# A change to a kernel

A Trainium2 kernel in Tile. Each change is traced through the code before it is run; then its result is given, and at the end why.

## The reference

~~~python
import jax, jax.numpy as jnp
from jax import lax
import numpy as np
D_MODEL = 1024
BATCH = 1
SEQ = 2048
DEPTH = 1
CHUNK = 64
EXPAND = 2
E_A = EXPAND * D_MODEL // 2
E_B = EXPAND * D_MODEL // 2
A_GROUPS = 8
A_BLOCK = 128
B_GROUPS = 8
CONV_WIDTH = 31
PLE_DIM = 256
NORM_EPS = 1e-6
LN_EPS = 1e-5
N_IN = 3 * E_A + 3 * E_B + 2 * D_MODEL
SPLIT_IDX = [E_A, 2 * E_A, 3 * E_A, 3 * E_A + E_B, 3 * E_A + 2 * E_B,
             3 * E_A + 3 * E_B, 3 * E_A + 3 * E_B + D_MODEL]
kernel_name = "hybrid_gmlp_conformer_gated_trunk"
def _rmsnorm(x, g):
    xf = x.astype(jnp.float32)
    y = xf * lax.rsqrt(jnp.mean(xf * xf, axis=-1, keepdims=True) + NORM_EPS)
    return (y * g.astype(jnp.float32)).astype(x.dtype)
def _normalize(x):
    xf = x.astype(jnp.float32)
    mu = jnp.mean(xf, axis=-1, keepdims=True)
    var = jnp.mean(jnp.square(xf - mu), axis=-1, keepdims=True)
    return (xf - mu) * lax.rsqrt(var + LN_EPS)
def _chunk_causal_mask():
    c = jnp.arange(A_BLOCK) // CHUNK
    return c[:, None] >= c[None, :]
def _spatial_gating_branch(u, v, z, ln_g, ln_b, ws, bs):
    b_, s_, _ = v.shape
    v = (_normalize(v) * ln_g.astype(jnp.float32) + ln_b.astype(jnp.float32)).astype(u.dtype)
    ws = jnp.where(_chunk_causal_mask()[None], ws, jnp.zeros_like(ws))
    vb = v.reshape(b_, s_ // A_BLOCK, A_BLOCK, A_GROUPS, E_A // A_GROUPS)
    mixed = jnp.einsum('gij,bnjgc->bnigc', ws, vb) + bs.T[:, :, None]
    mixed = mixed.reshape(b_, s_, E_A)
    return u * mixed * jax.nn.silu(z)
def _conformer_conv_branch(a, a_gate, z, conv_w, conv_b, gn_g, gn_b):
    h = a * jax.nn.sigmoid(a_gate)
    h = lax.conv_general_dilated(
        h, conv_w[:, None, :].astype(h.dtype), window_strides=(1,),
        padding=[(CONV_WIDTH - 1, 0)], dimension_numbers=('NWC', 'WIO', 'NWC'),
        feature_group_count=E_B) + conv_b
    b_, s_, _ = h.shape
    hn = _normalize(h.reshape(b_, s_, B_GROUPS, E_B // B_GROUPS)).reshape(b_, s_, E_B)
    hn = (hn * gn_g.astype(jnp.float32) + gn_b.astype(jnp.float32)).astype(a.dtype)
    return jax.nn.silu(hn) * jax.nn.silu(z)
def setup_inputs(seed: int = 0) -> dict:
    key = jax.random.key(seed)
    ks = jax.random.split(key, 20)
    f32 = jnp.float32
    nrm = lambda k, shape, scale: jax.random.normal(k, shape, f32) * scale
    return {
        "x": nrm(ks[0], (BATCH, SEQ, D_MODEL), 1.0),
        "p": nrm(ks[1], (DEPTH, BATCH, SEQ, PLE_DIM), 1.0),
        "norm_g": 1.0 + nrm(ks[2], (DEPTH, D_MODEL), 0.05),
        "w_in": nrm(ks[3], (DEPTH, D_MODEL, N_IN), D_MODEL ** -0.5),
        "b_in": nrm(ks[4], (DEPTH, N_IN), 0.02),
        "a_ln_g": 1.0 + nrm(ks[5], (DEPTH, E_A), 0.05),
        "a_ln_b": nrm(ks[6], (DEPTH, E_A), 0.02),
        "a_ws": nrm(ks[7], (DEPTH, A_GROUPS, A_BLOCK, A_BLOCK), A_BLOCK ** -0.5),
        "a_bs": 1.0 + nrm(ks[8], (DEPTH, A_GROUPS, A_BLOCK), 0.1),
        "b_conv_w": nrm(ks[9], (DEPTH, CONV_WIDTH, E_B), CONV_WIDTH ** -0.5),
        "b_conv_b": nrm(ks[10], (DEPTH, E_B), 0.02),
        "b_gn_g": 1.0 + nrm(ks[11], (DEPTH, E_B), 0.05),
        "b_gn_b": nrm(ks[12], (DEPTH, E_B), 0.02),
        "w_pa": nrm(ks[13], (DEPTH, E_A, D_MODEL), E_A ** -0.5),
        "w_pb": nrm(ks[14], (DEPTH, E_B, D_MODEL), E_B ** -0.5),
        "w_out": nrm(ks[15], (DEPTH, D_MODEL, D_MODEL), D_MODEL ** -0.5),
        "ple_norm_g": 1.0 + nrm(ks[16], (DEPTH, D_MODEL), 0.05),
        "w_ple_gate": nrm(ks[17], (DEPTH, D_MODEL, D_MODEL), D_MODEL ** -0.5),
        "w_ple": nrm(ks[18], (DEPTH, PLE_DIM, D_MODEL), PLE_DIM ** -0.5),
        "final_g": 1.0 + nrm(ks[19], (D_MODEL,), 0.05),
    }
def reference(x, p, norm_g, w_in, b_in, a_ln_g, a_ln_b, a_ws, a_bs, b_conv_w, b_conv_b,
              b_gn_g, b_gn_b, w_pa, w_pb, w_out, ple_norm_g, w_ple_gate, w_ple, final_g):
    for i in range(DEPTH):
        h = _rmsnorm(x, norm_g[i])
        proj = jnp.einsum('bsd,dn->bsn', h, w_in[i]) + b_in[i]
        u, v, za, ab, ab_gate, zb, g_a, g_b = jnp.split(proj, SPLIT_IDX, axis=-1)
        y_a = _spatial_gating_branch(jax.nn.gelu(u), jax.nn.gelu(v), za,
                                     a_ln_g[i], a_ln_b[i], a_ws[i], a_bs[i])
        y_b = _conformer_conv_branch(ab, ab_gate, zb, b_conv_w[i], b_conv_b[i],
                                     b_gn_g[i], b_gn_b[i])
        merged = (jax.nn.sigmoid(g_a) * jnp.einsum('bse,ed->bsd', y_a, w_pa[i])
                  + jax.nn.sigmoid(g_b) * jnp.einsum('bse,ed->bsd', y_b, w_pb[i]))
        x = x + jnp.einsum('bsd,de->bse', merged, w_out[i])
        ple_gate = jax.nn.sigmoid(jnp.einsum('bsd,de->bse', _rmsnorm(x, ple_norm_g[i]), w_ple_gate[i]))
        x = x + ple_gate * jnp.einsum('bsk,kd->bsd', p[i], w_ple[i])
    return _rmsnorm(x, final_g)
_drawn_inputs = setup_inputs
def setup_inputs(seed=0):
    import zlib
    import numpy as np
    out = dict(_drawn_inputs(seed))
    spreads = {}
    factors = {'b_in': 5.833,
     'a_ln_g': 6.916,
     'a_ln_b': 31.952,
     'a_bs': 3.316,
     'b_conv_b': 8.0,
     'b_gn_g': 5.645,
     'b_gn_b': 26.707,
     'ple_norm_g': 25.757}
    for name, (base, spread) in spreads.items():
        noise = np.random.default_rng([zlib.crc32(name.encode()), seed]).standard_normal(out[name].shape)
        drawn = base * np.exp(spread * noise) if base else spread * noise
        out[name] = __import__('jax').numpy.asarray(drawn.astype(out[name].dtype))
    for name, factor in factors.items():
        out[name] = (out[name] * factor).astype(out[name].dtype)
    return out
~~~

## The kernel

This version passes the check below. Parts that the changes do not touch are left out, as marked.

~~~python
from contextlib import ExitStack
import concourse.bass as bass
import concourse.tile as tile
from concourse import mybir
from concourse._compat import with_exitstack
F32 = mybir.dt.float32
F32R = mybir.dt.float32r
AF = mybir.ActivationFunctionType
ALU = mybir.AluOpType
PSUM = bass.MemoryType.PSUM
P = 128
S = 2048
D = 1024
KT = D // P
TAPS = 31
HALO = TAPS - 1
PLE_K = 2
T = 512
NB = S // T
NT = T // P
RMS_EPS = 1e-6
LN_EPS = 1e-5
LATENCY, SAME = 130.0, {"dve": 60.0, "act": 60.0}
TABLE, DMA_NS, DMA_RATE = 1283.0, 2000.0, 360.0
WINDOW, GRACE, SWITCH = 300, 50.0, 100
# ... lines 26 to 35 stand in the diff
    def __init__(self, tc):
        self.tc = tc
        self.ops = []
        self.seen = {}
        self.rings = {}
        self.far = set()
        self.lag = 0
        self.rank = []
    def add(self, engine, ns, ins, out, *ins_, also=(), table=None):
        me, wait, tiles = len(self.ops), set(), set()
        aps = [(a, False) for a in ins_ if hasattr(a, "offset")] + [(a, True) for a in (out, *also)]
        for a, writes in aps:
            if a.space not in (bass.MemoryType.SB, PSUM) and a.name not in self.far:
                continue
            row = a.ap[0][0]
            first = a.offset % row
            last = first + sum(step * (n - 1) for step, n in a.ap[1:])
            past = self.seen.get(a.name)
            if past is None:
                past = self.seen[a.name] = []
                t = a.tensor
                self.rings.setdefault(t.tag, (t.tag_meta.bufs, []))[1].append(a.name)
            tiles.add(a.name)
            whole = a.space == PSUM
            over = [op for f, l, op, w in past if (w or writes) and (whole or (f <= last and first <= l))]
            wait.update(over)
            if writes:
                past[:] = [p for p in past if not (first <= p[0] and p[1] <= last)]
            past.append((first, last, me, writes))
        wait.discard(me)
        self.ops.append((engine, ns, ins, wait, tiles, table))
        self.rank.append(me + self.lag)
    def fix_order(self):
        ops, seq = self.ops, self.schedule()
        last = {}
        for i in seq:
            engine, many = ops[i][0], ops[i][2]
            for ins in many if isinstance(many, list) else [many]:
# ... lines 74 to 76 left out
                if engine != "dma":
                    last[engine] = ins.ins.name
    def schedule(self):
# ... lines 80 to 82 left out
        users = [[] for _ in range(n)]
# ... lines 84 to 104 left out
        def slot(i):
            at = 0.0
            for t in ops[i][4]:
# ... lines 108 to 114 left out
                if k >= bufs:
                    if len(freed[tag]) <= k - bufs:
                        return None
                    at = max(at, sorted(freed[tag])[k - bufs])
            return at
        while len(order) < n:
# ... lines 121 to 123 left out
            for e, c in cand.items():
                picks = []
                for i in c:
                    if rank[i] > rank[by_rank[oldest]] + WINDOW:
                        continue
                    at = slot(i)
# ... lines 130 to 156 left out
            for u in users[i]:
                same = ops[u][0] == e
# ... lines 159 to 166 left out
        self.tok = slice(s * W, (s + 1) * W)
        self.gu, self.sz, self.sg, self.hc = {}, {}, {}, {}
class Block:
    def __init__(self, i):
        self.i, self.s, self.h = i, i // 2, slice(i % 2 * T, i % 2 * T + T)
        self.tok = slice(i * T, (i + 1) * T)
        self.r = None
@with_exitstack
def hybrid_trunk_kernel(
    ctx, tc, x, xT, pT, w_s, w_v, w_pa, w_pb, w_out, w_pg, w_ple, wsT, bs, vecs, b_in, b_v, conv_w, consts, outT
):
    nc = tc.nc
    pe = nc.tensor
    cst = ctx.enter_context(tc.tile_pool(name="cst", bufs=1))
# ... lines 181 to 184 left out
    def tt(out, a, b, op):
        plan.add("dve", out.free_size() / 0.96 + 100, nc.vector.tensor_tensor(out, a, b, op), out, a, b)
    def stt(out, a, s, b, op0, op1):
        ins = nc.vector.scalar_tensor_tensor(out, a, s, b, op0, op1)
        plan.add("dve", out.free_size() / 0.96 + 140, ins, out, a, s, b)
    def ts(out, a, s0, s1, op0, op1=ALU.bypass):
        ins = nc.vector.tensor_scalar(out, a, s0, s1, op0, op1)
        plan.add("dve", out.free_size() / (0.96 if a.space == PSUM else 1.92) + 140, ins, out, a, s0, s1)
    def ac(out, a, func, **kw):
        both = func == AF.Ln
        load = [nc.scalar.preload_act_table_set("natural_log_exp_and_others")] if both else []
        ins = nc.scalar.copy(out, a) if func == AF.Copy and not kw else nc.scalar.activation(out, a, func, **kw)
        table = None if func in (AF.Copy, AF.Identity, AF.Square) else AF.Ln if func == AF.Exp else func
        ns = out.free_size() / 1.2 + 110 + 93 * sum(not isinstance(v, float) for v in kw.values())
        extra = [kw["accum_out"]] if "accum_out" in kw else []
        plan.add("act", ns, load + [ins], out, a, kw.get("bias"), kw.get("scale"), also=extra, table=table)
    def mm(out, lhsT, rhs, start, stop, **kw):
        n = rhs.free_size() / 2.4
        ns = 4 * n + 9 if rhs.dtype == F32 else n + 13.5
        plan.add("pe", ns, pe.matmul(out, lhsT=lhsT, rhs=rhs, start=start, stop=stop, **kw), out, lhsT, rhs)
    def words(a):
        return a.bitcast(F32) if a.dtype == F32R else a
    def dma(out, a):
        ns = 4 * P * out.free_size() / DMA_RATE
        plan.add("dma", ns, nc.sync.dma_start(words(out), words(a)), out, a)
    def memset(out, value):
        plan.add("dve", out.free_size() / 1.92 + 129, nc.vector.memset(out, value), out)
    def ring(tag, shape, dt=F32):
        return sb.tile([P, *shape], dt, name=tag, tag=tag, bufs=BUFS[tag])
    def work(dt=F32):
        return ring("a", [T], dt)
    def slots(n, dt=F32R):
        two = [[ring("B", [KT // 2, T], dt) for _ in range(2)] for _ in range(n)]
        return [[t[k // 4][:, k % 4, :] for k in range(KT)] for t in two]
    def psum(tag="ps", bufs=6):
        return psp.tile([P, T], F32, name=tag, tag=tag, bufs=bufs)
    def dram(name, shape):
# ... lines 222 to 229 stand in the diff
        ps = psum()
        mm(ps, zero[:, :P], zero, True, True)
# ... lines 232 to 242 stand in the diff
    centre, o128 = conr[:, 0, :], conr[:, 1, :]
    bi = cst.tile([P, 64], F32, name="bi")
    ws = cst.tile([P, KT, P], F32, name="ws")
    bt = cst.tile([P, KT, P], F32, name="bt")
    cw = cst.tile([P, KT, TAPS], F32, name="cw")
    shapes = {"xs": [3, 2 * NT], "bst": [2 * NT, 2, 6], "mv": [2 * NT, 2], "vs": [3, 2 * NT]}
    small = {k: cst.tile([P, *v], F32, name=k) for k, v in shapes.items()}
    def load_constants():
# ... lines 251 to 256 stand in the diff
        ac(conr, con2, AF.Copy)
        dma(bi, b_in)
        dma(cw, conv_w)
    def setup_mixer():
        dma(ws, wsT)
        dma(bt, bs.partition_broadcast(P))
# ... lines 263 to 285 stand in the diff
            got = []
            for i in range(7):
                w = ring("w", [2, KT // 2, P], F32R)
                dma(w, kept_w[pair, i])
                got.append(w)
            return got
        raw = [ring("r", [2, T]) for _ in range(2)]
        for i in range(2):
            dma(raw[i], w_s[pair, i].rearrange("p (c i) -> p c i", i=T))
        a21, a11, a22, a12 = raw[0][:, 0, :], raw[0][:, 1, :], raw[1][:, 0, :], raw[1][:, 1, :]
        def total(a, b):
            t = ring("s", [T])
            tt(t, a, b, ALU.add)
            return t
        s1 = total(a21, a22)
        s2 = total(a11, s1)
        s4 = total(a12, s2)
        got = []
        for i, src in enumerate((s1, a11, s4, a12, s2, None, a22)):
            if src is None:
                src = total(a11, a21)
            w = ring("w", [2, KT // 2, P], F32R)
            flat = w.rearrange("p c k i -> p c (k i)")
            split(flat[:, 0, :], flat[:, 1, :], src)
            got.append(w)
            if NS > 1:
                d = kept_w[pair, i] = dram(f"w{pair}_{i}", [2, KT // 2, P])
                dma(d, w)
        return got
    def product(w, xh, xl, h=ALL):
        hi, lo = w
        ps = psum()[:, h]
        most = list(range(KT - 1))
        order = [(a, k) for k in most for a in "hm"] + [("l", k) for k in most] + [(a, KT - 1) for a in "hml"]
        for j, (a, k) in enumerate(order):
            mm(ps, (lo if a == "l" else hi)[:, k, :], (xl if a == "m" else xh)[k][:, h], j == 0, j == 3 * KT - 1)
        return ps
    def part(ps, w, x, start):
        n = KT // 2
        order = [(a, k) for k in range(n) for a in "hm"] + [("l", k) for k in range(n)]
        for j, (a, k) in enumerate(order):
            wk, xk = w[:, int(a == "l"), k, :], x[int(a == "m")][k]
            mm(ps, wk, xk, start and j == 0, j == 3 * n - 1, skip_group_check=True)
    def unit(w, X):
        s1, a11, s4, a12, s2, s3, a22 = w
        e = psum()
        part(e, s1, X["T1"], True)
        p5 = work()
        ac(p5, e, AF.Copy, scale=-1.0)
        a = psum()
        part(a, a11, X["B11"], True)
        b = psum()
        ac(b, a, AF.Copy, scale=-1.0)
# ... lines 339 to 348 left out
    def activated(got, func, n0):
        out = {}
        for (q, h), src in got.items():
            dst = src if src.space != PSUM else work()
            ac(dst, src, func, bias=bi[:, n0 + q : n0 + q + 1])
            out[q, h] = dst
        return out
    def rsqrt(v, e, out, h=ALL, t=None, y=None):
        if t is None:
            t, y = work()[:, h], work()[:, h]
        ac(t, v, AF.Ln, bias=eps[:, e : e + 1])
        ac(y, t, AF.Exp, scale=-0.5)
        ac(t, y, AF.Square)
        stt(t, v, (RMS_EPS, LN_EPS)[e], t, ALU.add, ALU.mult)
        stt(out, t, 3.0, y, ALU.subtract, ALU.mult)
    def rsqrt_small(v, e, out, tmp):
        ac(tmp, v, AF.Ln, bias=eps[:, e : e + 1])
        ac(out, tmp, AF.Exp, scale=-0.5)
        tt(tmp, out, out, ALU.mult)
        stt(tmp, v, (RMS_EPS, LN_EPS)[e], tmp, ALU.add, ALU.mult)
        stt(out, tmp, 3.0, out, ALU.subtract, ALU.mult)
        ts(out, out, -0.5, None, ALU.mult)
    def add_square(acc, src, first, h=ALL):
        if first:
            ac(acc, src, AF.Square)
            return
        sq = work()[:, h]
        ac(sq, src, AF.Square)
        tt(acc, acc, sq, ALU.add)
    def p_split(i):
        if i % 2 == 0:
            p_split.hi, p_split.lo = (ring("B", [KT // 2, T], F32R) for _ in range(2))
        b = blocks[i]
        b.ph, b.pl = (a[:, i % 2 * 2 : i % 2 * 2 + 2, :] for a in (p_split.hi, p_split.lo))
        for k in range(PLE_K):
            p = work()
            dma(p, pT[:, k, b.tok])
            split(b.ph[:, k, :], b.pl[:, k, :], p)
    def st_ple(i, c, w):
        hi, lo = w
        b = blocks[i]
        for j in range(4):
            ps = psum()
            for k in range(PLE_K):
                wh, wl = hi[:, 2 * j + k, :], lo[:, 2 * j + k, :]
                mm(ps, wh, b.ph[:, k, :], k == 0, False)
                mm(ps, wh, b.pl[:, k, :], False, False)
                mm(ps, wl, b.ph[:, k, :], False, k == PLE_K - 1)
            t = work()
# ... lines 398 to 460 stand in the diff
        if kk == 0:
            b.vps = [psum() for _ in range(NT)]
        if (h, j) == (1, 0):
            b.bst = small["bst"]
            b.bv = ring("r", [D])
            dma(b.bv, b_v.partition_broadcast(P))
        for k in range(2):
            kt = 2 * kk + k
            xh, xl = b.at[f"B{kt // 4 + 1}{h + 1}"]
            for t in range(NT):
                hs, ls = (a[kt % 4][:, t * P : (t + 1) * P] for a in (xh, xl))
                mm(b.vps[t], hs, hi[:, k, :], kt == 0, False)
                mm(b.vps[t], ls, hi[:, k, :], False, False)
                mm(b.vps[t], hs, lo[:, k, :], False, kt == KT - 1)
        if kk == 3:
            for t in range(NT):
                v = work()
                tt(v, b.vps[t], b.bv[:, c * T : (c + 1) * T], ALU.add)
                ac(v, v, AF.Gelu_apprx_tanh)
                st = b.bst[:, h * NT + t, c, :]
                plan.add("dve", 602, nc.vector.bn_stats(st, v), st, v)
                dma(far_of[b.s]["V"][:, h * NT + t, c * T : (c + 1) * T], v)
    def v_rms(b):
        b.mv = mv = small["mv"]
        b.vs = s = small["vs"]
        for t in range(2 * NT):
            plan.add("dve", 80, nc.vector.bn_aggr(mv[:, t, :], b.bst[:, t]), mv[:, t, :], b.bst[:, t])
        ts(s[:, 0, :], mv[:, :, 1], 1.0, None, ALU.mult)
        rsqrt_small(s[:, 0, :], 1, s[:, 1, :], s[:, 2, :])
    def v_group(b, g):
        v = ring("r", [2 * NT, P])
        dma(v, far_of[b.s]["V"][:, :, g * P : (g + 1) * P])
        for t in range(2 * NT):
            ts(v[:, t, :], v[:, t, :], b.mv[:, t, 0:1], b.vs[:, 1, t : t + 1], ALU.subtract, ALU.mult)
        return v
    def put_parts(y, b, name, g, h, tag="a"):
        hi = ring(tag, [T], F32R)
        ac(hi, y, AF.Copy)
        lo = y.bitcast(F32R)
        tt(lo, y, words(hi), ALU.subtract)
        for t, p in ((hi, "h"), (y, "l")):
            dma(far_of[b.s][name + p][:, g, h * T : (h + 1) * T], t)
    def st_u(b, j, w):
        b.gu[j] = activated(unit(w, b.at), AF.Gelu_apprx_tanh, 2 * j)
    def st_za(b, j, w):
        vs = [v_group(b, 2 * j + q) for q in range(2)]
        sz = activated(unit(w, b.at), AF.Silu, 16 + 2 * j)
        gu = b.gu.pop(j)
        for (q, h), z in sz.items():
            g = 2 * j + q
            pm = psum()
            for t in range(NT):
                mm(pm[:, t * P : (t + 1) * P], vs[q][:, h * NT + t, :], ws[:, g, :], t == 0, True, skip_group_check=True)
            u = gu[q, h]
            tt(z, z, u, ALU.mult)
            y3, p3 = (a.rearrange("p (t i) -> p t i", i=P) for a in (u, pm))
            stt(y3, p3, g_aln[:, g : g + 1], bt[:, g : g + 1, :].broadcast_to([P, NT, P]), ALU.mult, ALU.add)
            tt(u, u, z, ALU.mult)
            put_parts(u, b, "ya", g, h)
    def st_keep(b, j, w, func, n0, name):
        for (q, h), t in activated(unit(w, b.at), func, n0 + 2 * j).items():
            dma(far_of[b.s][name][:, 2 * j + q, h * T : (h + 1) * T], t)
        done.add((name, b.s, j))
# ... lines 524 to 543 stand in the diff
        for i in range(n):
            if not behind or behind[0][1] not in done:
# ... lines 546 to 559 stand in the diff
                    ac(dst, src, AF.Copy, scale=s)
                else:
                    stt(dst, src, s, dst, ALU.mult, ALU.add)
                plan.lag = 0
            return go
        def mean():
            tt(a[0], a[0], a[1], ALU.add)
        def centred(h):
            c, sq = (t[:, h * T : (h + 1) * T] for t in a)
            hi, lo = ring("n", [T], F32R), ring("n", [T], F32R)
            split(hi, lo, c)
            xc = centred.xc = psum("pq", 2)
            mm(xc, centre, hi, True, False)
            mm(xc, centre, lo, False, True)
            ac(sq, xc, AF.Square)
            hi, lo = ring("n", [T], F32R), ring("n", [T], F32R)
            split(hi, lo, sq)
            var = centred.var = psum("pq", 2)
            mm(var, o128, hi, True, False)
            mm(var, o128, lo, False, True)
        def finish_b(h):
            y, t = (t[:, h * T : (h + 1) * T] for t in a)
            rsqrt(centred.var, 1, y, t=t, y=y)
            stt(y, centred.xc, -0.5, y, ALU.mult, ALU.mult)
            ac(y, y, AF.Silu, bias=b_gn[:, g : g + 1], scale=g_gn[:, g : g + 1])
            z = ring("n", [T])
# ... lines 586 to 591 stand in the diff
    def y_load(b, name):
        b.y = {} if not hasattr(b, "y") else b.y
        two = []
        for p in "hl":
            tiles = [ring("B", [KT // 2, T], F32R) for _ in range(2)]
            for c in range(2):
                dma(tiles[c], far_of[b.s][name + p][:, 4 * c : 4 * c + 4, b.h])
            two.append([tiles[k // 4][:, k % 4, :] for k in range(KT)])
        b.y[name] = two
    def gate_tile(b, name, n):
        t = work()
# ... lines 603 to 618 stand in the diff
        xt = work()[:, h]
        dma(xt, xT[:, n, b.i * T + h.start : b.i * T + h.stop])
# ... lines 621 to 633 stand in the diff
    def x1_norm(b, k, h=ALL):
        t = work()[:, h]
        stt(t, b.X[k][:, h], half[:, 0, k : k + 1], b.r[:, h], ALU.mult, ALU.mult)
        split(b.xnh[k][:, h], b.xnl[k][:, h], t)
    def st_pgate(b, n, w, h=ALL, first=None):
        first = n == 0 if first is None else first
        p = work()[:, h]
        dma(p, ple[:, n, b.i * T + h.start : b.i * T + h.stop])
        s = work()[:, h]
        ac(s, product(w, b.xnh, b.xnl, h), AF.Sigmoid)
        x2 = b.X[n][:, h]
        tt(s, s, p, ALU.mult)
        tt(x2, x2, s, ALU.add)
        add_square(b.ss[:, h], x2, first, h)
    def finish(b, k, h=ALL):
        o = b.X[k][:, h]
        stt(o, o, half[:, 1, k : k + 1], b.r[:, h], ALU.mult, ALU.mult)
        dma(outT[:, k, b.i * T + h.start : b.i * T + h.stop], o)
    blocks = [Block(i) for i in range(NB)]
    sups = [Sup(s) for s in range(NS)]
    seq = []
    def do(f, *a):
        seq.append((0.0, None, lambda w: f(*a)))
    def std(w, n, f, *a):
        seq.append((5.5, lambda: load_w(w, n), lambda got: f(*a, got)))
    def two(b, n0, j, f, *more):
        seq.append((19.1, lambda: load_unit(b.s, n0 // 2 + j), lambda got: f(b, j, got, *more)))
    def mix(products, rest):
        for j, p in enumerate(products):
            std(*p)
            for r in rest[j * len(rest) // len(products) : (j + 1) * len(rest) // len(products)]:
# ... lines 665 to 688 stand in the diff
        def A(j):
            two(b, 0, j, st_u)
            two(b, 16, j, st_za)
        def zb(j):
            two(b, 40, j, st_keep, AF.Silu, 40, "zb")
        def ga(j):
# ... lines 695 to 713 stand in the diff
        do(y_load, i1, "yb")
        for n in range(KT):
# ... lines 716 to 737 stand in the diff
        while ahead < len(seq) and (ahead <= j or at < AHEAD):
            n, ld, _ = seq[ahead]
            if callable(ld):
                got[ahead] = ld()
            elif ld == "same":
                got[ahead] = next(got[k] for k in range(ahead - 1, -1, -1) if k in got)
            at += n
# ... lines 745 to 751 stand in the diff
    plan.fix_order()
def kernel(**inputs):
    import numpy as np
    import concourse.bacc as bacc
    from concourse.bass_utils import run_bass_kernel_spmd
    def arr(name):
        return np.asarray(inputs[name])
    def wtiles(w):
        k, n = w.shape
        return w.reshape(k // P, P, n // P, P).transpose(2, 1, 0, 3)
    def cols(v):
        return v.reshape(-1, P).T
    x = arr("x")[0]
    p = arr("p")[0, 0]
    w_in = arr("w_in")[0]
    names = ["norm_g", "a_ln_g", "a_ln_b", "b_conv_b", "b_gn_g", "b_gn_b", "ple_norm_g"]
    eye = np.eye(P, dtype=np.float32)
    one = np.ones((P, P), np.float32)
    w_s = w_in.reshape(2, 4, P, 32, 2, P).transpose(3, 0, 2, 4, 1, 5)[:, :, :, ::-1]
    arrays = {
        "x": x,
        "xT": x.reshape(S, KT, P).transpose(2, 1, 0),
        "pT": p.reshape(S, PLE_K, P).transpose(2, 1, 0),
        "w_s": w_s.reshape(32, 2, P, D),
        "w_v": w_in[:, D : 2 * D].reshape(4, 2, P, 2, 512).transpose(3, 0, 2, 1, 4).reshape(8, P, 2, 512),
        "w_pa": wtiles(arr("w_pa")[0]),
        "w_pb": wtiles(arr("w_pb")[0]),
        "w_out": wtiles(arr("w_out")[0]),
        "w_pg": wtiles(arr("w_ple_gate")[0]),
        "w_ple": arr("w_ple")[0].reshape(2, P, 2, 4, P).transpose(2, 1, 3, 0, 4).reshape(2, P, 8, P),
# ... lines 782 to 785 left out
        "b_v": arr("b_in")[0, D : 2 * D],
        "conv_w": arr("b_conv_w")[0].reshape(TAPS, KT, P).transpose(2, 1, 0),
        "consts": np.stack([eye, one / D, eye - one / P, one / P], axis=1),
# ... lines 789 to 791 left out
    args = [
        nc.dram_tensor(k, v.shape, mybir.dt.from_np(v.dtype), kind="ExternalInput").ap() for k, v in arrays.items()
    ]
    args.append(nc.dram_tensor("outT", (P, KT, S), F32, kind="ExternalOutput").ap())
# ... lines 796 to 798 left out
    return r.results[0]["outT"].transpose(2, 1, 0).reshape(1, S, D)
~~~

## The check

Each version is built for the chip and then run in the instruction-level simulator with its race detector on. The run must end, and the outputs must be finite and agree with the reference within bounds. A version can fail by a data race, a semaphore race, a deadlock, NaN or inf, wrong values, a read of memory that it has not written, or a refusal by the build. The simulator fills memory that was never written with NaN and refuses most reads of bytes that still belong to an earlier tile. Tile gives a tile its slot at its first write; tiles of one tag take their slots in the order in which the code first writes them, while other ready work may be reordered; a deadlock over slots is found when the kernel is built. The race detector takes semaphore waits and drains, with what follows from them, as order. Queue order serves between TensorE's matmuls and transposes, except in the row-tile case below; on another engine it does not order a compute instruction's write after an earlier compute instruction's read, whatever the distance. It also counts as data races, when nothing orders them, two engines on one PSUM bank and 32-partition quadrant, reads included; two matmuls from different row tiles of one tiling mode into one bank and quadrant; and two Pool instructions in which different Q7 cores both read or both write the same 16 partitions, the cores being counted from each operand's start partition. A wait on an engine's compute instruction covers its earlier compute instructions. Most reads of SBUF or PSUM bytes last written under another tensor's name are refused, padding included.

## Change 1, to the kernel above

~~~diff
--- before.py
+++ after.py
@@ -26,10 +26,11 @@
 W = 2 * T
 NS = S // W
 WARM = 12
-AHEAD, PACE = 12.0, 0.75
+AHEAD, PACE = 12.0, (0.35, 0.55, 0.5)
 LAG = 150
-BUFS = {"B": 14, "c": 6, "w": 7, "r": 4, "s": 3, "a": 7, "n": 4}
-ORDER = "z0 A0 A1 G1 a0 z1 b0 A2 G2 a1 z2 b1 A3 G3 z3 a2 b2 a3 b3".split()
+EARLY = 24
+BUFS = {"B": 14, "c": 2, "d": 4, "w": 7, "r": 4, "s": 4, "a": 7, "n": 4}
+ORDER = "G0 A0 z0 A1 G1 a0 b0 A2 z1 G2 a1 b1 A3 z2 G3 a2 b2 z3 a3 b3".split()
 ORDER = [(o[0], int(o[1])) for o in ORDER]
 ALL = slice(0, T)
 class Plan:
@@ -222,8 +223,6 @@
         t = far.tile([P, *shape], F32, name=name, tag=name)
         plan.far.add(t.name if hasattr(t, "name") else t[:].name)
         return t
-    ones = cst.tile([P, P], F32, name="ones")
-    memset(ones, 1.0)
     zero = work(F32R)
     memset(words(zero), 0.0)
     for _ in range(WARM):
@@ -232,11 +231,9 @@
     eps = cst.tile([P, 2], F32, name="eps")
     memset(eps[:, 0:1], RMS_EPS)
     memset(eps[:, 1:2], LN_EPS)
-    hist = cst.tile([P, KT, HALO], F32, name="hist")
-    memset(hist, 0.0)
     vec = cst.tile([P, 8, KT], F32, name="vec")
     g_x, g_aln, b_aln, b_cv, g_gn, b_gn, g_pl, g_fi = (vec[:, i, :] for i in range(8))
-    half = cst.tile([P, 2, KT], F32, name="half")
+    half = cst.tile([P, 3, KT], F32, name="half")
     con = cst.tile([P, 2, P], F32, name="con")
     ident, o1024 = con[:, 0, :], con[:, 1, :]
     conr = cst.tile([P, 2, P], F32R, name="conr")
@@ -251,6 +248,7 @@
         dma(vec, vecs)
         for i, g in enumerate((g_pl, g_fi)):
             ts(half[:, i, :], g, -0.5, None, ALU.mult)
+        ts(half[:, 2, :], b_aln, float(D), None, ALU.mult)
         dma(con, consts[:, 0:2, :])
         con2 = work()[:, : 2 * P].rearrange("p (c i) -> p c i", i=P)
         dma(con2, consts[:, 2:4, :])
@@ -263,23 +261,36 @@
         memset(ws[64:128, :, 0:64], 0.0)
         for c in range(2):
             ps = psum()
-            mm(ps, ones, ws[:, 4 * c : 4 * c + 4, :], True, True)
+            mm(ps, o1024, ws[:, 4 * c : 4 * c + 4, :], True, True)
             pv = ps.rearrange("p (g i) -> p g i", i=P)
             for j in range(4):
                 g = 4 * c + j
-                stt(bt[:, g, :], pv[:, j, :], b_aln[:, g : g + 1], bt[:, g, :], ALU.mult, ALU.add)
+                stt(bt[:, g, :], pv[:, j, :], half[:, 2, g : g + 1], bt[:, g, :], ALU.mult, ALU.add)
     kept_w = {}
     ple = dram("ple", [KT, S])
+    part_a = dram("part_a", [KT, S])
+    glu = dram("glu", [KT, HALO + S])
+    for g in range(KT):
+        dma(glu[:, g, :HALO], words(zero)[:, :HALO])
     far_of = [{k: dram(f"{k}{s}", [KT, W]) for k in ("V", "yah", "yal", "ybh", "ybl", "ga", "gb", "zb")} for s in range(NS)]
     def split(hi, lo, src):
         ac(hi, src, AF.Copy)
         tt(lo, src, words(hi), ALU.subtract)
     def load_w(w, n):
         shape = list(w.shape[1:])[1:]
+        hi, lo = ring("w", shape, F32R), ring("w", shape, F32R)
+        kept = kept_w.get((w.name, n))
+        if kept:
+            for t, d in zip((hi, lo), kept):
+                dma(t, d)
+            return hi, lo
         raw = ring("r", shape)
         dma(raw, w[n])
-        hi, lo = ring("w", shape, F32R), ring("w", shape, F32R)
         split(hi, lo, raw)
+        if w is w_v:
+            kept = kept_w[w.name, n] = [dram(f"{w.name}_{n}{p}", shape) for p in "hl"]
+            for t, d in zip((hi, lo), kept):
+                dma(d, t)
         return hi, lo
     def load_unit(s, pair):
         if s:
@@ -398,63 +409,56 @@
             ac(t, ps, AF.Copy)
             dma(ple[:, 4 * c + j, b.tok], t)
     def x_square(b, t):
-        if t == 0:
-            b.xs = small["xs"]
+        b.xs = small["xs"]
         xt = ring("r", [D])
         dma(xt, x[b.s * W + t * P : b.s * W + (t + 1) * P, :])
         ac(xt, xt, AF.Square, accum_out=b.xs[:, 0, t : t + 1])
-    def x_rms(b):
-        s = b.xs
-        ts(s[:, 0, :], s[:, 0, :], 1.0 / D, None, ALU.mult)
-        rsqrt_small(s[:, 0, :], 0, s[:, 1, :], s[:, 2, :])
-        b.rx = ring("r", [2, T])
-        for h in range(2):
-            ps = psum("pq", 2)
-            for t in range(NT):
-                dg = work()[:, :P]
-                ts(dg, ident, s[:, 1, h * NT + t : h * NT + t + 1], None, ALU.mult)
-                mm(ps[:, t * P : (t + 1) * P], ones, dg, True, True)
-            ac(b.rx[:, h, :], ps, AF.Copy)
-    def operand(b, name, tag="B"):
-        n = 4 if tag == "B" else 2
-        b.at[name] = []
-        for _ in range(2):
-            tiles = [ring(tag, [n, T], F32R) for _ in range(4 // n)]
-            b.at[name].append([tiles[k // n][:, k % n, :] for k in range(4)])
+    def x_rms(b, h):
+        c = slice(h * NT, h * NT + NT)
+        v, r, tmp = (b.xs[:, i, c] for i in range(3))
+        ts(v, v, 1.0 / D, None, ALU.mult)
+        rsqrt_small(v, 0, r, tmp)
+        if h == 1:
+            b.rx = ring("r", [2, T])
+        ps = psum("pq", 2)
+        for t in range(NT):
+            dg = work()[:, :P]
+            ts(dg, ident, r[:, t : t + 1], float(D), ALU.mult, ALU.mult)
+            mm(ps[:, t * P : (t + 1) * P], o1024, dg, True, True)
+        ac(b.rx[:, h, :], ps, AF.Copy)
+    def operand(b, name):
+        b.at[name] = [[t[:, k, :] for k in range(4)] for t in (ring("B", [4, T], F32R) for _ in range(2))]
     def put(b, name, k, src):
         hi, lo = b.at[name]
         split(hi[k], lo[k], src)
-    def x_second(b, k):
+    def x_plain(b, h, k):
+        if (h, k) == (1, 0):
+            b.at = {}
+        name = f"B{k // 4 + 1}{h + 1}"
+        if k % 4 == 0:
+            operand(b, name)
+        xt = work()
+        at = b.tok.start + h * T
+        dma(xt, xT[:, k, at : at + T])
+        stt(xt, xt, g_x[:, k : k + 1], b.rx[:, h, :], ALU.mult, ALU.mult)
+        put(b, name, k % 4, xt)
+    def x_sums(b, k):
         if k == 0:
-            b.at = {}
-        if k % 4 == 0:
-            operand(b, ("B12", "B22")[k // 4], "cB"[k // 4])
-        xt = work()
-        dma(xt, xT[:, k, b.tok.start + T : b.tok.stop])
-        stt(xt, xt, g_x[:, k : k + 1], b.rx[:, 1, :], ALU.mult, ALU.mult)
-        put(b, ("B12", "B22")[k // 4], k % 4, xt)
-    def x_others(b, k):
-        names = ("T1", "T2", "T3", "T4", "B11", "B21")
-        if k == 0:
-            for n in names:
+            for n in ("T1", "T2", "T3", "T4"):
                 operand(b, n)
         x1, x2 = (ring("r", [2, T]) for _ in range(2))
         for xt, kt in ((x1, k), (x2, 4 + k)):
             dma(xt, xT[:, kt, b.tok].rearrange("p (c i) -> p c i", i=T))
             stt(xt, xt, g_x[:, kt : kt + 1], b.rx, ALU.mult, ALU.mult)
         b11, b12, b21, b22 = x1[:, 0, :], x1[:, 1, :], x2[:, 0, :], x2[:, 1, :]
-        def total(a, c, op):
-            t = work()
-            tt(t, a, c, op)
-            return t
-        t1 = total(b11, b12, ALU.subtract)
-        put(b, "T1", k, t1)
-        t2 = total(b22, t1, ALU.add)
-        put(b, "T2", k, t2)
-        put(b, "T3", k, total(b12, b22, ALU.subtract))
-        put(b, "T4", k, total(b21, t2, ALU.subtract))
-        put(b, "B11", k, b11)
-        put(b, "B21", k, b21)
+        tt(b11, b11, b12, ALU.subtract)
+        put(b, "T1", k, b11)
+        tt(b11, b22, b11, ALU.add)
+        put(b, "T2", k, b11)
+        tt(b12, b12, b22, ALU.subtract)
+        put(b, "T3", k, b12)
+        tt(b21, b21, b11, ALU.subtract)
+        put(b, "T4", k, b21)
     def st_v(b, h, j, w):
         c, kk = divmod(j, 4)
         hi, lo = w
@@ -524,20 +528,15 @@
     def st_gate(b, j, w):
         b.sg[j] = activated(unit(w, b.at), AF.Sigmoid, 32 + 2 * j)
     def st_ab(b, j, w):
-        more()
         got, sg = unit(w, b.at), b.sg.pop(j)
-        hs = []
-        for q in range(2):
-            g = 2 * j + q
-            hc = ring("c", [HALO + W])
-            hs.append(hc)
-            ac(hc[:, :HALO], hist[:, g, :], AF.Copy)
         for (q, h), src in got.items():
             g = 2 * j + q
-            stt(hs[q][:, HALO + h * T : HALO + (h + 1) * T], src, bi[:, 24 + g : 25 + g], sg[q, h], ALU.add, ALU.mult)
+            t = sg[q, h]
+            stt(t, src, bi[:, 24 + g : 25 + g], t, ALU.add, ALU.mult)
+            at = HALO + b.s * W + h * T
+            dma(glu[:, g, at : at + T], t)
         for q in range(2):
-            ac(hist[:, 2 * j + q, :], hs[q][:, W:], AF.Copy)
-            conv(b, 2 * j + q, hs[q])
+            conv(b, 2 * j + q)
     behind = []
     done = {None}
     def more(n=10**6):
@@ -546,14 +545,18 @@
                 return i
             behind.pop(0)[0]()
         return n
-    def conv(b, g, hc):
-        a = []
+    def conv(b, g):
+        a, hcs = [], []
+        def load():
+            hc = ring("c", [HALO + W])
+            hcs.append(hc)
+            dma(hc, glu[:, g, b.s * W : b.s * W + W + HALO])
         def tap(j):
             def go():
                 plan.lag = LAG
                 if j == 0:
-                    a.extend(ring("c", [W]) for _ in range(2))
-                src, dst, s = hc[:, j : j + W], a[j % 2], cw[:, g, j : j + 1]
+                    a.extend(ring("d", [W]) for _ in range(2))
+                src, dst, s = hcs[0][:, j : j + W], a[j % 2], cw[:, g, j : j + 1]
                 if j == 0:
                     ac(dst, src, AF.Identity, bias=b_cv[:, g : g + 1], scale=s)
                 elif j == 1:
@@ -586,6 +589,7 @@
             dma(z, far_of[b.s]["zb"][:, g, h * T : (h + 1) * T])
             tt(z, y, z, ALU.mult)
             put_parts(z, b, "yb", g, h, "n")
+        behind.insert(max(0, len(behind) - EARLY), (load, None))
         behind.extend([(f, None) for f in [tap(j) for j in range(TAPS)] + [mean]])
         for h in range(2):
             behind.extend([(lambda h=h: centred(h), None), (lambda h=h: finish_b(h), ("zb", b.s, g // 2))])
@@ -603,16 +607,16 @@
         dma(t, far_of[b.s][name][:, n, b.h])
         return t
     def st_pa(b, n, w):
-        if n == 0:
-            (b.M,) = slots(1, F32)
-        sg = gate_tile(b, "ga", n)
-        tt(b.M[n], product(w, *b.y["ya"]), sg, ALU.mult)
+        t = gate_tile(b, "ga", n)
+        tt(t, product(w, *b.y["ya"]), t, ALU.mult)
+        dma(part_a[:, n, b.tok], t)
     def st_pb(b, n, w):
         if n == 0:
             b.mh, b.ml = slots(2)
-        t = gate_tile(b, "gb", n)
+        t, m = gate_tile(b, "gb", n), work()
+        dma(m, part_a[:, n, b.tok])
         tt(t, product(w, *b.y["yb"]), t, ALU.mult)
-        tt(t, b.M[n], t, ALU.add)
+        tt(t, m, t, ALU.add)
         split(b.mh[n], b.ml[n], t)
     def st_out(b, n, w, h=ALL, first=None):
         first = n == 0 if first is None else first
@@ -621,13 +625,13 @@
         if first and h.start == 0:
             (b.X,) = slots(1, F32)
             b.xnh, b.xnl = slots(2)
-            b.ss, b.r = ring("c", [T]), None
+            b.ss, b.r = ring("s", [T]), None
         x1 = b.X[n][:, h]
         tt(x1, product(w, b.mh, b.ml, h), xt, ALU.add)
         add_square(b.ss[:, h], x1, first, h)
     def rms(b, h=ALL):
         if b.r is None:
-            b.r = ring("c", [T])
+            b.r = ring("s", [T])
         ps = psum("pq", 2)[:, h]
         mm(ps, o1024, b.ss[:, h], True, True)
         rsqrt(ps, 0, b.r[:, h], h)
@@ -665,24 +669,13 @@
                 do(*r)
     def v_items(b, h):
         return [(w_v, j, st_v, b, h, j) for j in range(8)]
-    do(load_constants)
-    for c in range(2):
-        for i in range(NB):
-            if c == 0:
-                do(p_split, i)
-            f = lambda got, i=i, c=c: st_ple(i, c, got)
-            seq.append((5.5, (lambda c=c: load_w(w_ple, c)) if i == 0 else "same", f))
-            if c == 0:
-                for t in (2 * i, 2 * i + 1):
-                    do(x_square, sups[0], t)
-                if i == NB - 1:
-                    do(x_rms, sups[0])
-            else:
-                for k in (2 * i, 2 * i + 1):
-                    do(x_second, sups[0], k)
-    for b in sups:
-        s = b.s
-        i0, i1 = blocks[2 * s], blocks[2 * s + 1]
+    def pair_items(w, f, two):
+        return [(w, n, (lambda a, n, got: [f(b, n, got) for b in a]), two, n) for n in range(KT)]
+    def x_early(b):
+        return [(x_square, b, t) for t in (4, 5, 6, 7)] + [(x_rms, b, 1)], [(x_plain, b, 1, k) for k in range(KT)] + [
+            (x_square, b, t) for t in (0, 1, 2, 3)
+        ] + [(x_rms, b, 0)]
+    def front(b, first):
         def G(j):
             two(b, 32, j, st_gate)
             two(b, 24, j, st_ab)
@@ -695,19 +688,22 @@
             two(b, 48, j, st_keep, AF.Sigmoid, 48, "ga")
         def gb(j):
             two(b, 56, j, st_keep, AF.Sigmoid, 56, "gb")
-        mix(v_items(b, 1), [(x_others, b, k) for k in range(4)])
-        G(0)
-        mix(v_items(b, 0), [(setup_mixer,)] if s == 0 else [])
+        mix(v_items(b, 1), [(x_plain, b, 0, k) for k in range(KT)])
+        mix(v_items(b, 0), [(x_sums, b, k) for k in range(4)] + ([(setup_mixer,)] if first else []))
         do(v_rms, b)
         for f, j in ORDER:
             dict(G=G, A=A, z=zb, a=ga, b=gb)[f](j)
-        do(y_load, i0, "ya")
-        do(y_load, i1, "ya")
-        for n in range(KT):
-            std(w_pa, n, st_pa, i0, n)
-        for n in range(KT):
-            std(w_pa, n, st_pa, i1, n)
-        seq.append((0.0, None, lambda w: more()))
+    def part_a_of(s, rest):
+        both = blocks[2 * s : 2 * s + 2]
+        for i in both:
+            do(y_load, i, "ya")
+        for j in range(KT):
+            us = 11.0
+            seq.append((us, lambda j=j: load_w(w_pa, j), lambda got, j=j: [st_pa(i, j, got) for i in both]))
+            for r in rest[j * len(rest) // KT : (j + 1) * len(rest) // KT]:
+                do(*r)
+    def back(s):
+        i0, i1 = blocks[2 * s], blocks[2 * s + 1]
         do(y_load, i0, "yb")
         for n in range(KT):
             std(w_pb, n, st_pb, i0, n)
@@ -716,22 +712,37 @@
             std(w_pb, n, st_pb, i1, n)
         for n in range(KT):
             std(w_out, n, st_out, i0, n)
-        nxt = sups[s + 1] if s + 1 < NS else None
-        rest = [(rms, i0)] + [(x1_norm, i0, k) for k in range(KT)]
-        if nxt:
-            rest = rest + [(x_square, nxt, t) for t in range(2 * NT)] + [(x_rms, nxt)]
-        mix([(w_out, n, st_out, i1, n) for n in range(KT)], rest)
-        rest = [(rms, i1)] + [(x1_norm, i1, k) for k in range(KT)]
-        if nxt:
-            rest = rest + [(x_second, nxt, k) for k in range(4)]
-        mix([(w_pg, n, st_pgate, i0, n) for n in range(KT)], rest)
-        rest = [(rms, i0)] + [(finish, i0, k) for k in range(KT)]
-        if nxt:
-            rest = rest + [(x_second, nxt, k) for k in range(4, 8)]
-        mix([(w_pg, n, st_pgate, i1, n) for n in range(KT)], rest)
+        mix([(w_out, n, st_out, i1, n) for n in range(KT)], [(rms, i0)] + [(x1_norm, i0, k) for k in range(KT)])
+        mix([(w_pg, n, st_pgate, i0, n) for n in range(KT)], [(rms, i1)] + [(x1_norm, i1, k) for k in range(KT)])
+        mix([(w_pg, n, st_pgate, i1, n) for n in range(KT)], [(rms, i0)] + [(finish, i0, k) for k in range(KT)])
         do(rms, i1)
         for k in range(KT):
             do(finish, i1, k)
+    def pace(i):
+        pace.now = i
+    pace(0)
+    do(load_constants)
+    e0, e1 = x_early(sups[0])
+    rest = e0 + e1
+    for c in range(2):
+        for i in range(NB):
+            if c == 0:
+                do(p_split, i)
+            f = lambda got, i=i, c=c: st_ple(i, c, got)
+            seq.append((5.5, (lambda c=c: load_w(w_ple, c)) if i == 0 else "same", f))
+            j = c * NB + i
+            for r in rest[j * len(rest) // 8 : (j + 1) * len(rest) // 8]:
+                do(*r)
+    front(sups[0], True)
+    e0, e1 = x_early(sups[1])
+    part_a_of(0, e0 + e1)
+    do(pace, 1)
+    front(sups[1], False)
+    do(pace, 2)
+    back(0)
+    part_a_of(1, [])
+    seq.append((0.0, None, lambda w: more()))
+    back(1)
     got, ahead, at = {}, 0, 0.0
     due = 0.0
     for j, (us, load, run) in enumerate(seq):
@@ -745,7 +756,7 @@
             ahead += 1
         run(got.get(j))
         at -= us
-        due += us * PACE
+        due += us * PACE[pace.now]
         due -= more(int(due))
         if not behind:
             due = 0.0
~~~

### Trace

1. Hunks in order.
- Constants: `PACE` becomes a triple, `EARLY = 24`, "c" goes 6 to 2, "d" (4) is new, "s" goes 3 to 4, and `ORDER` starts with G0.
- `ones` and `hist` go. `half` gets a third row, `b_aln * D`.
- `setup_mixer` multiplies by `o1024`.
- New DRAM tiles are `part_a`, `glu` (with 30 zero columns) and kept `w_v` halves.
- `x_rms` runs per half. `x_plain` and `x_sums` replace `x_second` and `x_others`.
- `st_ab` writes `glu`; `conv` loads `hc` from it and takes accumulators from "d".
- `st_pa`/`st_pb` pass through `part_a`. `ss` and `r` move to "s".
- The sequence becomes front 0, part_a 0, front 1, back 0, part_a 1, drain, back 1.

2. Does removing `ones` change values? `o1024` holds 1/D. In `x_rms`, dg = ident * r * 1024, so the product gives r in every row. In the mixer, sum / D times `half[:, 2]` gives sum * b_aln. `half[:, 2]` is written in `load_constants`, after `dma(vec, vecs)`. One pointer scalar beside an fp32 immediate is an ordinary operand pair.

3. Operands. `x_plain(b,1,k)` makes B12 at k=0 and B22 at k=4; `x_plain(b,0,k)` makes B11 and B21. `b.at = {}` runs only at (1,0), the first call per super. `st_v` with h=1 reads B12 and B22, complete before `front`. With h=0 it reads B11 and B21, filled during the h=1 items. `rx[:,1]` is written by `x_rms(b,1)`, and `rx[:,0]` by `x_rms(b,0)` before any h=0 use.

4. `x_sums` in place: b11 = b11-b12 (T1), then b22+T1 (T2), b12 = b12-b22 (T3), b21 = b21-T2 (T4). Each source is intact when used: b12 is overwritten after T1, and b22 never. The values match the removed code.

5. Does "B" (14 slots) deadlock? The eight operands take 16 tiles. `unit` names seven weights; its first two products are printed and the rest is left out. The printed weights s1, a11, s4, a12, s2, s3, a22 fit the seven-product form, whose right operands are T1..T4, B11, B21, B22. That leaves B12 for `st_v` alone, and its last read is h=1, kt=3. In super 0 the p tiles (4), B12/B22 (4), B11/B21 (4) and T (8) make 20. The 20th needs six freed: four p tiles and two of B12. All six end before `x_sums`. In part_a 0, ya takes 8 and the early B12/B22 take 4, which is 12. In front 1 the steady load is again 14.

6. Back 0: yb 4, mh/ml 4, then mh0+yb1+mh1 = 12. With X0 (2) and mh0, mh1 it stays under 14. `xnh`/`xnl` take slots at first write in `x1_norm`: mh1 4, X0 2, xn0 4, X1 2 = 12. It fits.

7. `glu` indices. Super 0 writes columns 30..1053 and loads 0..1053; columns 0..29 are zeros from `words(zero)`. Super 1 writes 1054..2077 and loads 1024..2077, whose first 30 are tokens 994..1023 from super 0. The shape KT x 2078 holds this. `conv(b, ...)` is called after the DMA loop of `st_ab`, so every load follows its writes in code, and both pass through tracked tiles.

8. `behind.insert(max(0, len(behind)-EARLY), ...)`. A conv queues 36 items plus its load. For g=0 the index is 0. For g=1 the length is 37 and the index 13, after load 0 and 12 taps. For g=2 the place falls just before g=1's last 24 items, after g=0's final tap, so hc0 can release its slot. A load never precedes an earlier load or follows its own tap 0. "c" = 2 suffices, and "d" = 4 holds two convs.

9. No `more()` stands before `back(0)`. Can `y_load(i0,"yb")` read unwritten DRAM? Super 0 queues about 8*37 = 296 items. After G0, front 0 gives 26*19.1*0.35 = 174, and part_a 0 gives 88*0.35 = 31. Front 1's v items give 88*0.55 = 48, together 253. Front 1's units give 28*19.1*0.55 = 294 more. The remaining 43 super 0 items stand ahead of super 1's in the queue and finish early there. Their zb keys are all in `done` by then. Super 1 is drained explicitly before `back(1)`.

10. Gating. In super 0 the first `finish_b` of conv 2 comes after roughly 108 items, about 16 units; z1 is done 12 units after G0. A blocked head only keeps `due` growing, and z1..z3 always arrive.

11. PSUM "pq" (2). `centred` holds `xc` and `var` until `finish_b`. Now `x_rms` in part_a 0 and `rms` in back 0 can ask for a pq tile between them. Is that a cycle? `finish_b` uses the d tiles as t and y, and "n" for the rest. It needs neither that pq tile nor "a". It is traced within the next item or two, some tens of operations later against `WINDOW = 300`. Reordering releases the slots. The scheduler's picking lines are left out.

12. "s" (4). Back uses ss0, r0, ss1, r1, exactly four. `total` uses "s" only for s=0, in front 0. In back 1 the first ss waits for one from back 0, already finished in code.

13. "r" (4): rx, bv, x1, x2 fill it during `x_sums`. The `w_v` loads of h=0 now come from DRAM, and `load_unit`'s first raw tiles wait for the x1/x2 traced before them, whose readers do not depend on them.

14. Kept `w_v`: shape [2, 512], stored at h=1 and read at h=0 and in super 1. Keys (name, n) do not meet (pair, i). `part_a` is written for both blocks before its super's `st_pb` reads.

15. Space in bytes per partition. Rings, with a "c" slot padded to 4224: 114688 + 2*4224 + 16384 + 28672 + 16384 + 8192 + 14336 + 8192 = 215296; before, 213760. Constants lose 512 + 960 and gain 32: about 13952 before, 12512 now. Totals are 227712 and 227808, against 229376 active. The growth is 96 bytes. The Trainium skill's SBUF page names a descriptor scratch of 16 KiB; the passing total already exceeds what that would leave, so this kernel does not reserve that much.

16. Weighing. No fault was followed to a failure. The riskiest new access is `y_load` of "yb" in back 0 without a drain, closed by `PACE[pace.now]` and the queue order. Second comes the pq sharing across `centred` and `finish_b`, closed by `rsqrt(centred.var, 1, y, t=t, y=y)` taking no further tile. The forecast is a pass, with residual doubt over slots and space.

Verdict before the run: it passes the check (chance of passing: 82 in 100).

### Result

The version passed the check. It also gave the right result on a Trainium2 chip.

## Why change 1 passed

A near version produced NaN or inf:

~~~text
NonfiniteError: ybh0_123 has 131072 nan elements, 50%
~~~

From that version to this one (the hunks that bear on the fault; 11 others are left out):

~~~diff
--- before.py
+++ after.py
@@ -27,9 +27,9 @@
 NS = S // W
 WARM = 12
-AHEAD, PACE = 12.0, 0.75
+AHEAD, PACE = 12.0, (0.35, 0.55, 0.5)
 LAG = 150
 EARLY = 24
-BUFS = {"B": 14, "c": 6, "w": 7, "r": 4, "s": 3, "a": 7, "n": 4}
-ORDER = "z0 A0 A1 G1 a0 z1 b0 A2 G2 a1 z2 b1 A3 G3 z3 a2 b2 a3 b3".split()
+BUFS = {"B": 14, "c": 2, "d": 4, "w": 7, "r": 4, "s": 4, "a": 7, "n": 4}
+ORDER = "G0 A0 z0 A1 G1 a0 b0 A2 z1 G2 a1 b1 A3 z2 G3 a2 b2 z3 a3 b3".split()
 ORDER = [(o[0], int(o[1])) for o in ORDER]
 ALL = slice(0, T)
~~~

The easiest break was the GLU and convolution of groups 0 and 1. This change removes the explicit `G(0)` from the per-super code, and the old `ORDER` held only G1, G2 and G3. In `front`, G now runs solely through `for f, j in ORDER`. The new string, `"G0 A0 z0 A1 G1 ..."`, supplies the missing call.

The near version kept the old string with the new `front`. `st_gate` and `st_ab` therefore never ran for j = 0, and `conv` was never queued for g = 0 and 1. Nothing wrote those groups of `ybh0`.

The message fits exactly. The first `y_load` transfer covers `4 * c : 4 * c + 4` by `b.h`: 128 x 4 x 512 = 262144 elements. Two unwritten groups are 128 x 2 x 512 = 131072, the reported 50%. The NaN itself comes from the checker's fill of unwritten memory. The deciding rule lies in the code: every group of "yb" read by `y_load` needs a G call, `G(j)` for groups 2j and 2j+1.

Late convolutions are a separate risk, because no `more()` precedes `back(0)`. The near version's faster 0.75 pace did not cause its NaN. In the passing version, G0's items queue first and the pace drains super 0 during front 1.

The trace in hindsight. The forecast was right. Step 9 mostly decided it: it follows `y_load` of "yb", and its 296 queued and 28 units recount correctly; but G0's own `st_ab` item also drains 6, so about 259 are drained and 37 left. It takes G0 as given. No step matches the removed `G(0)` against `ORDER`, so the near version's fault was not examined.

Step 9 is also false in one phrase: that the remaining items "stand ahead of super 1's in the queue". `behind.insert(max(0, len(behind) - EARLY), (load, None))` puts super 1's first load ahead of up to 24 of them; this is harmless.

Step 5 leans on the left-out part of `unit`, and step 11 on left-out scheduler lines. The pass settles their slot doubts and step 15's space doubt.

To carry over. When a hand-written call is removed because an order string is meant to cover it, list every index the string issues and match it against every group the later load reads. Do this before counting whether the queued work drains in time.
